# A change to a kernel

A Trainium2 kernel in raw Bass. Each change is traced through the code before it is run; then its result is given, and at the end why.

## The inputs

From the reference program:

~~~python
D_MODEL = 1024
BATCH = 1
SEQ = 256
DEPTH = 1
MLA_HEADS = 8
MLA_NOPE = 64
MLA_ROPE = 32
MLA_QK = MLA_NOPE + MLA_ROPE
MLA_V = 64
MLA_W = MLA_HEADS * MLA_V
MLA_Q_RANK = 256
MLA_KV_RANK = 128
ROPE_THETA = 10000.0
Q_BLOCK = 128
RWKV_HEADS = 8
RWKV_N = 64
RWKV_W = RWKV_HEADS * RWKV_N
DECAY_LORA = 64
AAA_LORA = 64
GATE_LORA = 128
MIX_W = MLA_W + RWKV_W
MLA_IN = MLA_Q_RANK + MLA_KV_RANK + MLA_ROPE
RWKV_IN = 3 * RWKV_W + DECAY_LORA + AAA_LORA + GATE_LORA
IN_W = MLA_IN + RWKV_IN
N_GROUPS = 4
EXPERTS_PER_GROUP = 8
N_EXPERTS = N_GROUPS * EXPERTS_PER_GROUP
TOP_K = 2
D_EXPERT = 256
NORM_EPS = 1e-6
LNX_EPS = 64e-5
DEPTH_2 = 2
A_HEADS = 8
A_NOPE = 64
A_ROPE = 32
A_KV_RANK = 128
A_V_DIM = 64
A_SCALE = (A_NOPE + A_ROPE) ** -0.5
IDX_HEADS = 8
IDX_DIM = 64
TOPK_MAX = 256
B_HEADS = 4
B_QK_DIM = 64
B_V_DIM = 2 * B_QK_DIM
C_HEADS = 16
C_GROUPS = 4
C_HPG = C_HEADS // C_GROUPS
C_DIM = 64
CMP_LEN = 32
CMP_STRIDE = 16
CMP_HIDDEN = 128
SEL_BLOCK = 64
SEL_TOPN = 16
def setup_inputs(seed=0):
    out = dict(first_inputs(seed))
    for name, value in second_inputs(seed + 1).items():
        if name != "x":
            out[name + "_2"] = value
    return out
def setup_inputs(seed=0):
    import zlib
    import numpy as np
    out = dict(_drawn_inputs(seed))
    spreads = {}
    factors = {'g_cq': 3.49,
     'rw_w2': 3.15,
     'rw_k_k': 4.184,
     'rw_k_a': 4.534,
     'rw_lnx_g': 2.893,
     'rw_lnx_b': 3.533,
     'b_group': 5.366,
     'b_expert': 4.38,
     'norm_mix_2': 5.955,
     'norm_ffn_2': 6.47,
     'norm_final_2': 8.102,
     'ev_kv_gain_2': 8.0,
     'ev_lambda_2': 7.837,
     'ev_subln_2': 8.0,
     'od_cmp_pe_2': 15.657}
    for name, (base, spread) in spreads.items():
        noise = np.random.default_rng([zlib.crc32(name.encode()), seed]).standard_normal(out[name].shape)
        drawn = base * np.exp(spread * noise) if base else spread * noise
        out[name] = __import__('jax').numpy.asarray(drawn.astype(out[name].dtype))
    for name, factor in factors.items():
        out[name] = (out[name] * factor).astype(out[name].dtype)
    return out
~~~

## The kernel

This version passes the check below. Parts that the changes do not touch are left out, as marked.

~~~python
import math
from collections import namedtuple
from contextlib import ExitStack
import numpy as np
import concourse.bass as bass
from concourse import mybir
ALU = mybir.AluOpType
ACT = mybir.ActivationFunctionType
AX_X = mybir.AxisListType.X
F32 = mybir.dt.float32
BF16 = mybir.dt.bfloat16
F16 = mybir.dt.float16
I32 = mybir.dt.int32
P = 128
SEQ = 256
TT = SEQ // P
D = 1024
# ... lines 18 to 34 left out
N_GROUPS, PER_GROUP = 4, 8
# ... lines 36 to 76 left out
    before = (i < j).astype(np.float32) - (i < half)
# ... lines 78 to 98 left out
class Link:
    def __init__(self, eng, sem, base=0):
        self.eng, self.sem, self.base, self.n = eng, sem, base, 0
    def __call__(self, ins):
# ... lines 103 to 108 stand in the diff
class Stage:
    def __init__(self, nc, name, names):
        self.nc, self.name, self.names = nc, name, names
    def __enter__(self):
# ... lines 113 to 137 left out
class Projection:
    NAMES = ["gain_in", "w0_in", "w1_in", "recips", "rstd", "normed", "turned", "high_T", "low_T", "hi_ready", "lo_ready", "product",
             "moved", "norm_link"]
    def __init__(self, nc, name, ctx, con, src, gain, w, tiles, y, first, late=None, rooms=None, ready=None):
# ... lines 142 to 151 left out
        self.sT_hi = big_sb("sT_hi", [P, KC, SEQ], F16)
# ... lines 153 to 156 left out
        self.pY = ctx.enter_context(nc.psum_tensor(f"{name}_pY", [P, 2, TT, 512], F32))
    def take(self, sems):
        (self.gain_in, w0_in, w1_in, self.recips, self.rstd, self.normed, self.turned, self.high_T, self.low_T, self.hi_ready,
         self.lo_ready, self.product, self.moved, self.norm_link) = sems
# ... lines 161 to 168 left out
    def high_part(self, act, k):
# ... lines 170 to 174 left out
        else:
            act.wait_ge(self.w_in[k % 2], 16 * (k // 2))
            act.wait_ge(self.product, k - 1)
# ... lines 178 to 184 left out
    def begin_act(self, act):
# ... lines 186 to 204 left out
        for c in range(KC):
            act.wait_ge(self.turned, c // 2 + 1)
            self.nc.scalar.activation(self.sT_hi[:, c, :], self.pT[:, c // 2, c % 2 * SEQ:(c % 2 + 1) * SEQ], ACT.Copy,
                                      scale=self.gcol[:, c:c + 1]).then_inc(self.high_T, 1)
        self.high_part(act, 1)
    def begin_dve(self, dve):
# ... lines 211 to 214 left out
        for c in range(KC):
            dve.wait_ge(self.high_T, c // 2 * 2 + 2)
            self.nc.vector.scalar_tensor_tensor(self.sT_lo[:, c, :], self.pT[:, c // 2, c % 2 * SEQ:(c % 2 + 1) * SEQ],
                                                self.gcol[:, c:c + 1], self.sT_hi[:, c, :], ALU.mult,
# ... lines 219 to 247 left out
    def multiply(self, pe, k):
        n, slot = self.tiles[k][1], k % 2
        pe.wait_ge(self.hi_ready, k + 1)
        if k >= 2:
            pe.wait_ge(self.moved, k - 1)
        for term, (x, w) in enumerate(((self.sT_hi, self.w_hi), (self.sT_lo, self.w_hi), (self.sT_hi, self.w_lo))):
            if term == 2:
                pe.wait_ge(self.lo_ready, k + 1)
            for t in range(TT):
                for c in range(KC):
                    if k == 0 and t == 0 and term < 2:
                        pe.wait_ge(self.low_T if term else self.high_T, c + 1)
                    ins = self.nc.tensor.matmul(self.pY[:, slot, t, 0:n], x[:, c, t * P:(t + 1) * P], w[:, slot, c, 0:n],
                                                start=(term == 0 and c == 0), stop=(term == 2 and c == KC - 1),
                                                skip_group_check=True)
        ins.then_inc(self.product, 1)
    def move(self, act, k):
        at, n = self.tiles[k]
        act.wait_ge(self.product, k + 1)
        self.nc.scalar.activation(self.y[:, :, at:at + n], self.pY[:, k % 2, :, 0:n], ACT.Copy,
                                  scale=1.0 / W_SCALE).then_inc(self.moved, 1)
LateInputs = namedtuple("LateInputs", "x_in identity_in tile_in early_set squared")
Kept = namedtuple("Kept", "gain pick crowded selects parts marks")
LateInputs = namedtuple("LateInputs", "x_in identity_in tile_in early_set squared")
Kept = namedtuple("Kept", "gain pick crowded selects parts marks")
def pair_of(wt, n):
    return wt[:, n].rearrange("p c n -> p (c n)")[:, 0:2 * D].rearrange("p (c n) -> p c n", c=2)
def out_swiglu(nc, name, con, oT, w_out, wt, pairs_in, gain, n_blocks, w_gate, w_up, w_down, x, xn, start=(), last=None):
# ... lines 276 to 278 left out
    with ExitStack() as ctx:
# ... lines 280 to 293 left out
        pY = ctx.enter_context(nc.psum_tensor(f"{name}_pY", [P, TT, D], F32))
# ... lines 295 to 298 left out
        with Stage(nc, name, ["pair2_in", "pair3_in", "gain_in", "wo_hi", "wo_lo", "out_done", "x_added", "x_squares", "x_recips", "x_roots",
# ... lines 300 to 318 left out
            with nc.Block(no_gpsimd_drain=True) as block:
# ... lines 320 to 412 left out
                def _(dve):
# ... lines 414 to 434 left out
                    def add_out(t, n, order):
                        own = x[:, t, n * 512:(n + 1) * 512]
                        dve.wait_ge(out_done, order)
                        nc.vector.scalar_tensor_tensor(own, pY[:, t, n * 512:(n + 1) * 512], 1.0 / W_SCALE, own, ALU.mult,
# ... lines 439 to 475 left out
                    def add_final(t):
                        for n in range(2):
                            own = x[:, t, n * 512:(n + 1) * 512]
                            dve.wait_ge(summed, 2 * t + n + 1)
                            nc.vector.scalar_tensor_tensor(own, pY[:, t, n * 512:(n + 1) * 512], 1.0 / W_SCALE, own, ALU.mult,
# ... lines 481 to 500 left out
                def _(pe):
                    T = nc.tensor
                    def project(t, c, n, term, first, last):
                        source, by = ((oT_hi, wo_hi), (oT_lo, wo_hi), (oT_hi, wo_lo))[term]
                        return T.matmul(pY[:, t, n * 512:(n + 1) * 512], source[:, c, t * P:(t + 1) * P], by[:, c, n * 512:(n + 1) * 512],
                                        start=first, stop=last, skip_group_check=True)
# ... lines 507 to 514 left out
                    def clear(t, n, order):
                        pe.wait_ge(x_added, order)
                        T.matmul(pY[:, t, n * 512:(n + 1) * 512], zeros[:, 0:P], zeros[:], start=True, stop=False, skip_group_check=True)
# ... lines 518 to 528 left out
                    def down_one(s, t, j, half, n, stop):
                        h, w = ((h_hi, wd_hi), (h_hi, wd_lo), (h_lo, wd_hi))[n]
                        at = j * SEQ + t * P
                        return T.matmul(pY[:, t, half * 512:(half + 1) * 512], h[:, s, at:at + P], w[:, s, j, half * 512:(half + 1) * 512],
                                        start=False, stop=stop, skip_group_check=True)
# ... lines 534 to 589 left out
def all_experts(nc, con, keep, w_gate, w_up, w_down, scratch, x, ring, slots, pB, sems, x_summed):
# ... lines 591 to 596 left out
    gain, ident16 = keep.gain, keep.marks[:, 0:P]
# ... lines 598 to 609 left out
    pY = pB[:, 4:8, :].rearrange("p (t h) n -> p t (h n)", t=TT)
# ... lines 611 to 667 left out
    def vector(dve):
# ... lines 669 to 698 left out
        nc.vector.tensor_scalar(wT[:], pY[0:N_EXPERTS, 0, 0:SEQ], 1.0 / W_SCALE, None, ALU.mult).then_inc(wT_out, 1)
# ... lines 700 to 705 left out
        for t, half in X_ORDER:
            own = slice(half * 512, (half + 1) * 512)
            nc.vector.scalar_tensor_tensor(x[:, t, own], pY[:, t, own], 1.0 / W_SCALE, x[:, t, own], ALU.mult, ALU.add)\
                .then_inc(x_summed, 1)
    def tensor(pe):
        def all_sums(start, stop):
            for t in range(TT):
                for h in range(2):
                    ins = nc.tensor.matmul(pY[:, t, h * 512:(h + 1) * 512], zeros[:, 0:P], zeros[:],
                                           start=start, stop=stop, skip_group_check=True)
# ... lines 716 to 727 left out
        def down(e, s, turn):
            pe.wait_ge(down_lo, e + 3)
            pe.wait_ge(hidden_lo, e + 1)
            for t in range(TT):
                for j in range(NJ):
                    at = j * SEQ + t * P
                    for h, w in ((h_hi, wd_hi), (h_hi, wd_lo), (h_lo, wd_hi)):
                        for half in range(2):
                            ins = nc.tensor.matmul(pY[:, t, half * 512:(half + 1) * 512],
                                                   h[:, s, at:at + P],
                                                   w[:, s, j, half * 512:(half + 1) * 512],
                                                   start=False, stop=False, skip_group_check=True)
# ... lines 740 to 742 left out
        for c in range(KC):
            for t in range(TT):
                for n, part in enumerate(keep.parts):
# ... lines 746 to 748 left out
        for t in range(TT):
            ins = nc.tensor.transpose(pY[0:N_EXPERTS, 0, t * P:(t + 1) * P], keep.pick[:, t].rearrange("p g e -> p (g e)"),
# ... lines 751 to 786 left out
def few_experts(nc, con, keep, views, slots, sources, x, h, y, room, small, pB, sems, x_summed, select):
# ... lines 788 to 791 left out
    gain, selects = keep.gain, keep.selects
    ident16 = keep.marks[:, 0:P]
# ... lines 794 to 799 left out
    pY = pB[:, 4:8, :].rearrange("p (t h) n -> p t h n", t=TT)
    GATED, UPPED, DOWNED = 1, 2, 3
    LAST = N_SETS - 1
    weight_sums = pY[:, 1, 1, 0:N_EXPERTS].rearrange("p (g e) -> p g e", e=GROUP)
# ... lines 804 to 815 left out
    def scalar(act):
        for g in range(N_SETS):
# ... lines 818 to 821 left out
            if g == 0:
                for b in range(4):
                    act.wait_ge(slots_turned, b + 1)
                    nc.scalar.activation(
                        into_tokens[:, 2 * b:2 * b + 2, :].rearrange("p g n -> p (g n)"),
                        pY[:, b // 2, b % 2, :], ACT.Copy).then_inc(slots_ready, 1)
# ... lines 828 to 838 left out
    def vector(dve):
# ... lines 840 to 847 left out
        def add_half(half):
            for t in range(TT):
                dve.wait_ge(summed, TT * half + t + 1)
                into = x[:, t, half * 512:(half + 1) * 512]
                nc.vector.tensor_tensor(into, into, pY[:, t, half, :], ALU.add).then_inc(x_summed, 1)
# ... lines 853 to 855 left out
        pick = keep.pick.rearrange("p t g e -> p t (g e)")
# ... lines 857 to 882 left out
    def tensor(pe):
        ident = con["identity"]
        def gather(g):
            for b in range(2):
                for c in range(4 * b, 4 * b + 4):
                    for t in range(TT):
                        for n, part in enumerate(keep.parts):
# ... lines 890 to 902 left out
        def turn_slots():
            for n in range(N_SETS):
                if n == N_SETS - 2:
                    pe.wait_ge(weighted, 1)
                for t in range(TT):
                    at = (n % 2) * SEQ + t * P
                    ins = nc.tensor.matmul(pY[:, n // 4, n // 2 % 2, at:at + P], selects[:, t, n * P:(n + 1) * P],
# ... lines 910 to 944 left out
        def scatter(g, half):
            pe.wait_ge((y_left, y_right)[half], g + 1)
            for t in range(TT):
                ins = nc.tensor.matmul(pY[:, t, half, :], into_tokens[:, g, t * P:(t + 1) * P], y[:, half * 512:(half + 1) * 512],
                                       start=(g == 0), stop=(g == LAST), skip_group_check=True)
# ... lines 950 to 1006 left out
FIRST_TILES = [(MLA_IN + 3 * RW_W, 256), (0, Q_RANK), (Q_RANK, KV_RANK + MLA_ROPE)] + \
# ... lines 1008 to 1010 left out
class FirstTiles:
    def __init__(self, stack, nc, ring, more, keep):
# ... lines 1013 to 1030 left out
        room = Room(keep)
# ... lines 1032 to 1034 left out
        self.rooms = {"xn": early, "w_hi": later, "w_lo": later, "sT_hi": later, "sT_lo": Room(keep[:, 2048:3072])}
        self.sT = tuple(Room(keep[:, n * 1024:(n + 1) * 1024]).take([P, KC, SEQ], F16) for n in range(2))
# ... lines 1037 to 1071 left out
def first_in(nc, con, x, w, m, wt, tokens, shift_in, low, marks, positions, identity, late):
    W0, A0, K_K = range(3)
    n_tiles = len(FIRST_TILES)
    shift_of = [0, 3, 4]
    scale = MLA_QK ** -0.5
    with ExitStack() as ctx:
        sb = lambda n, s, d=F32: ctx.enter_context(nc.sbuf_tensor("fi_" + n, s, d))
        pr = Projection(nc, "in1", ctx, con, x, w["g_mix"], w["w_in"], FIRST_TILES, m.feat, (wt, None), rooms=m.rooms)
# ... lines 1080 to 1099 left out
        with Stage(nc, "in1", Projection.NAMES + side) as sems:
# ... lines 1101 to 1122 left out
            with nc.Block(no_gpsimd_drain=True) as block:
                @block.sync
                def _(sp):
                    def shift(j):
                        sp.wait_ge(pr.moved, j + 1)
# ... lines 1128 to 1137 left out
                    for k in range(2, n_tiles):
# ... lines 1139 to 1143 left out
                    for j in range(n_tiles - 4, n_tiles):
                        shift(j)
                @block.gpsimd
                def _(pool):
# ... lines 1148 to 1150 left out
                    for n, (into, source) in enumerate(early):
                        nc.gpsimd.dma_start(into, source, allow_slow_non_contiguous=n == 0).then_inc(early_in, 16)
                    nc.gpsimd.dma_start(m.mu[:, lora_part:], mixing[:, lora_part:]).then_inc(mu_in, 16)
                    for into, source in rows:
                        nc.gpsimd.dma_start(into, source, allow_slow_non_contiguous=True).then_inc(rows_in, 16)
# ... lines 1156 to 1161 stand in the diff
                    pool.wait_ge(rest_in, 16 * len(rest))
                    link(nc.gpsimd.tensor_copy(low[:, 0, :], con["identity"]))
                    link(nc.gpsimd.tensor_copy(low[:, 1, :], con["diagonal"]))
                    link(nc.gpsimd.tensor_copy(marks[:, 0:P], con["identity"]))
                    link(nc.gpsimd.tensor_copy(marks[:, P:3 * P], con["counting"]))
                @block.scalar
                def _(act):
# ... lines 1169 to 1187 left out
                    for k in range(n_tiles):
                        if 1 <= k < n_tiles - 1:
# ... lines 1190 to 1241 left out
                def _(dve):
# ... lines 1243 to 1300 left out
                    for k in range(n_tiles):
                        if 1 <= k < n_tiles - 1:
# ... lines 1303 to 1310 left out
                        if k == 2:
                            dve.wait_ge(pr.moved, 2)
# ... lines 1313 to 1316 left out
                        if k == 3:
                            dve.wait_ge(pr.moved, 3)
# ... lines 1319 to 1366 left out
                def _(pe):
                    ident = con["identity"]
                    T = nc.tensor
                    def lora(t):
                        for which, bank in ((W0, (2, 1)[t]), (A0, (3, 2)[t])):
                            T.matmul(sc[:, bank, :], con["counting"][0:1, P:2 * P], m.row[0:1, which, :], start=True, stop=False,
                                     skip_group_check=True)
                        pe.wait_ge(lora_out, 1)
                        T.matmul(sc[:, (2, 1)[t], :], loraT[0:64, t, 0, :], m.lora[0:64, 0, :], start=False, stop=True,
                                 skip_group_check=True)
                        T.matmul(sc[:, (3, 2)[t], :], loraT[64:P, t, 0, :], m.lora[64:P, 0, :], start=False, stop=True,
                                 skip_group_check=True).then_inc(lora_done, 1)
# ... lines 1379 to 1385 left out
                    for k in range(n_tiles):
                        pr.multiply(pe, k)
                        if k == 2:
                            pe.wait_ge(pr.low_T, KC)
                            pe.wait_ge(pr.moved, 2)
# ... lines 1391 to 1394 left out
                        if k == 3:
# ... lines 1396 to 1404 left out
                            pe.wait_ge(pr.moved, 3)
# ... lines 1406 to 1431 left out
                            ins.then_inc(k_made, 1)
                        if k == 7:
                            pe.wait_ge(v_out, 1)
                            for u in range(PAIR_UNITS):
                                for t in range(TT):
# ... lines 1437 to 1442 stand in the diff
            "xt_half", "half_done", "half_out", "last_done", "final_x", "cleared", "r_done", "rhs_ready", "u_done", "u_ready",
            "z_done", "z_ready", "y_done", "recips", "y_roots", "vlink"]
TAIL_NAMES = ["router_in", "gains_made", "wo0_in", "wo1_in", "wo_hi", "wo_lo", "mla_scaled", "rw_done", "mix_turned", "sT_hi_out", "sT_lo_out",
              "out_done", "x_added", "x_squares", "x_recips", "x_roots", "normed", "xn_turned", "xT_left", "xT_right", "routed",
              "centred", "gap", "gate_exps", "experts_chosen", "counted", "xn_hi", "xn_lo", "flag_set", "x_summed", "end_squares", "end_recips",
              "end_roots"]
V_LEVELS = 2
def first_mix(nc, con, m, out, low, shifted, x, wt, w, ring, views, slots, expert, h, scratch, keep, start):
# ... lines 1451 to 1458 left out
    with ExitStack() as ctx:
# ... lines 1460 to 1471 left out
        pB = ctx.enter_context(nc.psum_tensor("rw_pB", [P, 8, 512], F32))
        wide = lambda n: work[:, n * TT * RW_W:(n + 1) * TT * RW_W].rearrange("p (t n) -> p t n", t=TT)
        decay, undo, before, tmp = (wide(n) for n in range(4))
# ... lines 1475 to 1491 left out
        P_BANK, O_BANK = (0, 1), (2, 3)
# ... lines 1493 to 1504 left out
        sT_hi, sT_lo = m.sT
# ... lines 1506 to 1514 left out
        xn_hi16, xn_lo16 = keep.parts
# ... lines 1516 to 1524 left out
        with Stage(nc, "rw", RW_NAMES + TAIL_NAMES + ["few_" + n for n in FEW_NAMES] + ["moe_" + n for n in MOE_NAMES]) as sems:
# ... lines 1526 to 1533 left out
            def select(t, lo, hi):
# ... lines 1535 to 1539 left out
                return nc.vector.tensor_tensor(keep.selects[:, tiles, lo * CAP:hi * CAP].rearrange(kinds[1], n=CAP),
                                               at_place[:, tiles, lo:hi].unsqueeze(len(shape) - 1).broadcast_to(shape),
                                               ids.broadcast_to(shape), ALU.is_equal)
            few = few_experts(nc, con, keep, views, slots, expert, x, h, few_y[:], Room(m.spare), small, pB, few_sems, x_summed, select)
            every_expert = all_experts(nc, con, keep, *expert, scratch, x, ring, slots, pB, moe_sems, x_summed)
            def if_few(eng):
                eng.wait_ge(flag_set, 1)
                return eng.value_load(keep.crowded[:], min_val=0, max_val=1)
            (heads_turned, k_out, qr_out, v_scaled, scored, least, exped, probs_turned, probs_left, probs_right, summed, placed,
             mla_squares, mla_recips, mla_roots, v_mixed, kk_recips, kk_roots,
             sums, ends, exps, carried, fed, turned, out_a, small_done, small_out, off_v, off_p, x_new, xt_new, w_done,
             w_out, x_done, pair_done, pair_out, masked, xt_half, half_done, half_out, last_done, final_x, cleared, r_done,
             rhs_ready, u_done, u_ready, z_done, z_ready, y_done, recips, y_roots, vlink) = sems
            with nc.Block(no_gpsimd_drain=True) as block:
                @block.sync
                def _(sp):
# ... lines 1556 to 1563 left out
                    sp.dma_start(keep.gain[:], cols(w["g_ffn"])).then_inc(router_in, 16)
# ... lines 1565 to 1608 left out
                def _(pe):
# ... lines 1610 to 1674 left out
                    def read_v(t, bank, which, stop):
                        for h in range(RW_H):
                            ins = T.matmul(pB[:, bank, hs(h)], AEBF[:, t * RW_H + h, which * P:(which + 1) * P], v[:, t, hs(h)],
                                           start=(h == 0), stop=stop, skip_group_check=True)
                        return ins
                    def from_state(bank, which):
                        for j in range(HP):
                            ins = T.matmul(pB[:, bank, j * P:(j + 1) * P], turned4[:, HP + j, which * P:(which + 1) * P], Z[:, j, :],
                                           start=False, stop=True, skip_group_check=True)
# ... lines 1684 to 1688 left out
                    def read_u(t):
                        for h in range(RW_H):
                            ins = T.matmul(pB[:, Y_BANK[t], hs(h)], AEBF[:, t * RW_H + h, P:2 * P], U[:, t, hs(h)],
                                           start=False, stop=True, skip_group_check=True)
                        ins.then_inc(y_done, 1)
                    def score(u):
# ... lines 1695 to 1697 left out
                        for i in range(2):
                            own = into[:, i, 0:NCOL].rearrange("p (a k) -> p a k", k=P)[:, 0:3:2, :]
                            T.matmul(own, low[:, 0, :], low[:, 1, :].unsqueeze(1).broadcast_to([P, 2, P]), start=True, stop=False,
                                     skip_group_check=True)
                        for t, c0, nk in SPAN:
                            for i in range(2):
                                T.matmul(into[:, i, c0:c0 + nk], m.qnT[half(i), u, t * P:(t + 1) * P], m.knT[half(i), u, 0:nk],
                                         start=False, stop=False, skip_group_check=True)
                        for t, c0, nk in SPAN:
                            for i in range(2):
                                group, h = divmod(2 * u + i, 4)
                                own = slice(32 * h, 32 * h + 32)
                                ins = T.matmul(into[:, i, c0:c0 + nk], m.qrT[own, group, t * P:(t + 1) * P], m.krT[own, group, 0:nk],
                                               start=False, stop=True, skip_group_check=True)
# ... lines 1712 to 1722 left out
                    def add_values(u):
# ... lines 1724 to 1729 left out
                        for n, (t, kb) in enumerate(((0, 0), (1, 0), (1, 1))):
                            for i in range(2):
                                at = t * P + i * MLA_V
                                ins = T.matmul(pB[:, O_BANK[u % 2], at:at + MLA_V], ET[:, u % 2, i, n * P:(n + 1) * P],
                                               m.v[:, kb, u * P + i * MLA_V:u * P + (i + 1) * MLA_V], start=(n == 0 and i == 0),
                                               stop=(n != 1), skip_group_check=True)
# ... lines 1736 to 1747 left out
                    for bank, at in ((Z_DECAY, 0), (Z_RATE, P)):
                        for t in range(TT):
# ... lines 1750 to 1754 left out
                            for h in range(t * HP // 2, (t + 1) * HP // 2):
                                for n in range(TT):
                                    ins = T.matmul(ends_at[:, h:h + 1], sig[:, n, h * P:(h + 1) * P], con["decay_ends"][:, n:n + 1],
                                                   start=(n == 0), stop=(n == TT - 1), skip_group_check=True)
                    ins.then_inc(ends, 1)
                    pe.wait_ge(k_out, 2)
                    pe.wait_ge(qr_out, 1)
# ... lines 1762 to 1772 stand in the diff
                    add_values(PAIR_UNITS - 1)
                    pe.wait_ge(placed, PAIR_UNITS)
                    turn(0)
                    pe.wait_ge(out_a, HP)
# ... lines 1777 to 1799 left out
                    for j in range(HP):
                        ms = slice(j * P, (j + 1) * P)
                        T.matmul(pB[:, S_BANK, ms], kd[:, 0, ms], v[:, 0, ms], start=(j == 0), stop=False, skip_group_check=True)
# ... lines 1803 to 1806 left out
                    for j in range(HP):
                        ms = slice(j * P, (j + 1) * P)
                        ins = T.matmul(pB[:, S_BANK, ms], bd[:, 0, ms], U[:, 0, ms], start=False, stop=True, skip_group_check=True)
# ... lines 1810 to 1832 left out
                    def multiply(t, c, half_no, term, first, last):
                        source, by = ((sT_hi, m.wo_hi), (sT_lo, m.wo_hi), (sT_hi, m.wo_lo))[term]
                        return T.matmul(pB[:, O_HALVES[t][half_no], :], source[:, c, t * P:(t + 1) * P],
                                        by[c][:, half_no * 512:(half_no + 1) * 512], start=first, stop=last, skip_group_check=True)
# ... lines 1837 to 1879 left out
                    earlier, every = keep.marks[:, P:2 * P], keep.marks[:, 2 * P:3 * P]
# ... lines 1881 to 1885 left out
                                           stop=(i == len(terms) - 1))
                    ins.then_inc(counted, 1)
                    held = if_few(pe)
                    with pe.If(held < 1):
# ... lines 1890 to 1895 stand in the diff
                    def exps_of(u):
                        act.wait_ge(least, u + 1)
                        if u >= 2:
                            act.wait_ge(probs_turned, u - 1)
# ... lines 1900 to 1906 left out
                    def right(u):
                        act.wait_ge(probs_turned, u + 1)
                        if u >= 2:
                            act.wait_ge(summed, u - 1)
                        copy(ET[:, u % 2, 1, :], pB[:, P_BANK[1], 0:NCOL]).then_inc(probs_right, 1)
                    def decays(t):
                        act.wait_ge(sums, TT + t + 1)
                        nc.scalar.activation(decay[:, t, :], pB[:, Z_DECAY[t], :], ACT.Exp, scale=-DECAY).then_inc(exps, 1)
                        nc.scalar.activation(undo[:, t, :], pB[:, Z_DECAY[t], :], ACT.Exp, scale=DECAY).then_inc(exps, 1)
                        nc.scalar.activation(before[:, t, :], pB[:, Z_RATE[t], :], ACT.Exp, scale=-DECAY).then_inc(exps, 1)
# ... lines 1917 to 1927 left out
                    copy(m.qrT.rearrange("p u n -> p (u n)"), pB[:, QR_BANK, :], -scale).then_inc(qr_out, 1)
                    act.wait_ge(ends, 1)
                    nc.scalar.activation(carry[:], ends_at, ACT.Exp, scale=-DECAY).then_inc(carried, 1)
                    decays(0)
                    decays(1)
# ... lines 1933 to 1941 stand in the diff
                            copy(A64[:, t].rearrange("p (m e) c -> p m e c", e=2)[:, :, e, :], small_of(t, e)).then_inc(small_out, 1)
                    for u in range(HP):
                        act.wait_ge(turned, u + 1)
                        copy(turned4[:, u, :], pB[:, TURN_BANKS[u], :]).then_inc(out_a, 1)
                    small(0)
# ... lines 1947 to 1994 left out
                    def high_T(t, n, order):
                        act.wait_ge(mix_turned, order)
                        copy(quad(sT_hi, t, n), chunks(turned_bank[t, n])).then_inc(sT_hi_out, 1)
# ... lines 1998 to 2047 left out
                def _(dve):
# ... lines 2049 to 2119 left out
                    def place(u):
# ... lines 2121 to 2124 left out
                        vec.tensor_tensor(out[:, :, u * P:(u + 1) * P].rearrange("p t (i d) -> p t i d", i=2),
                                          pB[:, O_BANK[at], 0:2 * P].rearrange("p (t i d) -> p t i d", t=TT, i=2),
                                          rden[:, u].unsqueeze(3).broadcast_to(shape), ALU.mult).then_inc(placed, 1)
                    def feed(t):
                        dve.wait_ge(exps, 3 * (t + 1))
                        vec.tensor_tensor(rd[:, t], r[:, t], decay[:, t], ALU.mult)
                        vec.tensor_tensor(kkd[:, t], kkd[:, t], before[:, t], ALU.mult)
                        vec.tensor_tensor(bd[:, t], bd[:, t], undo[:, t], ALU.mult)
                        link(vec.tensor_tensor(kd[:, t], k[:, t], undo[:, t], ALU.mult))
                        dve.sem_inc(fed, 1)
# ... lines 2135 to 2148 left out
                    smallest(1)
                    for u in range(PAIR_UNITS):
                        if u + 2 < PAIR_UNITS:
                            smallest(u + 2)
# ... lines 2153 to 2161 stand in the diff
                    vec.tensor_scalar(wo_gain[:], m.mla_gain, W_SCALE, None, ALU.mult).then_inc(gains_made, 1)
                    start_small(0)
                    start_small(1)
                    for n in range(1, V_LEVELS):
# ... lines 2166 to 2214 left out
                    def low_T(t, n, order):
                        dve.wait_ge(sT_hi_out, order)
                        vec.scalar_tensor_tensor(quad(sT_lo, t, n), chunks(turned_bank[t, n]), 1.0, quad(sT_hi, t, n), ALU.mult,
# ... lines 2218 to 2262 left out
                    groups, pick = logits[:, :, 0:N_GROUPS], keep.pick
# ... lines 2264 to 2282 left out
                    vec.tensor_scalar(keep.crowded[:], fullest[0:1, :], float(CAP), None, ALU.is_gt).then_inc(flag_set, 1)
# ... lines 2284 to 2304 left out
EVEN_TILES = [(768, 248), (1016, 248), (1264, 248), (512, 256), (0, 256), (256, 256)] + \
# ... lines 2306 to 2314 left out
def even_in(nc, con, x, xn, norm, w_in, y, first, e, low, kv_gain, w_uk, w_uv, lam, subln):
    n_tiles = len(EVEN_TILES)
    with ExitStack() as ctx:
        sb = lambda n, s: ctx.enter_context(nc.sbuf_tensor("ei_" + n, s, F32))
        pr = Projection(nc, "in2", ctx, con, x, norm, w_in, EVEN_TILES, y, first, ready=xn)
# ... lines 2320 to 2334 left out
        with Stage(nc, "in2", Projection.NAMES + side) as sems:
# ... lines 2336 to 2339 left out
            with nc.Block(no_gpsimd_drain=True) as block:
# ... lines 2341 to 2344 left out
                def _(pool):
# ... lines 2346 to 2354 left out
                    pool.wait_ge(pr.moved, 8)
                    rope(link, nc.gpsimd, part(1512, 8, 64), r64, tmpg)
                    pool.sem_inc(qb_roped, 1)
                    pool.wait_ge(pr.moved, 10)
# ... lines 2359 to 2361 left out
                def _(act):
# ... lines 2363 to 2365 left out
                    for k in range(n_tiles):
                        if 1 <= k < n_tiles - 1:
# ... lines 2368 to 2424 left out
                def _(dve):
# ... lines 2426 to 2442 left out
                    for k in range(n_tiles):
                        if 1 <= k < n_tiles - 1:
                            pr.low_part(dve, k + 1)
                        if k == 1:
                            dve.wait_ge(pr.moved, 1)
# ... lines 2448 to 2461 left out
                        if k == 3:
                            dve.wait_ge(pr.moved, 3)
# ... lines 2464 to 2469 left out
                        if k == 5:
                            dve.wait_ge(pr.moved, 4)
# ... lines 2472 to 2484 left out
                def _(pe):
# ... lines 2486 to 2492 left out
                    for k in range(n_tiles):
# ... lines 2494 to 2553 left out
def even_attention(nc, con, y, e, low, outT, start):
    units = 8
    with ExitStack() as ctx:
# ... lines 2557 to 2570 left out
        with Stage(nc, "ea", ["less_ready", "rooted", "spread_out", "sums", "lam_exps", "scored", "least", "exped", "weighed", "probs_turned", "probs_left",
# ... lines 2572 to 2575 left out
            with nc.Block(no_gpsimd_drain=True) as block:
# ... lines 2577 to 2581 left out
                def _(act):
                    def exps(u):
# ... lines 2584 to 2592 left out
                    def right(u):
                        act.wait_ge(probs_turned, u + 1)
                        if u >= 2:
                            act.wait_ge(summed, u - 1)
                        nc.scalar.activation(ET[:, u % 2, 1, :], pT[:, 1, 0:NCOL], ACT.Copy).then_inc(probs_right, 1)
# ... lines 2598 to 2603 left out
                    exps(0)
                    exps(1)
                    for u in range(units):
                        if u + 2 < units:
                            exps(u + 2)
# ... lines 2609 to 2613 left out
                        if not is_diff(u):
                            right(u)
# ... lines 2616 to 2689 left out
                def _(pe):
                    ident = con["identity"]
                    def score(u):
# ... lines 2693 to 2695 left out
                        for i in range(2):
                            if is_diff(u):
                                into = pS[:, at, i, 0:NCOL].rearrange("p (a k) -> p a k", k=P)[:, 0:3:2, :]
                                nc.tensor.matmul(into, low[:, 0, :], low[:, 1, :].unsqueeze(1).broadcast_to([P, 2, P]),
                                                 start=True, stop=False, skip_group_check=True)
                            else:
                                nc.tensor.matmul(pS[:, at, i, 0:NCOL], low[:, 0, :], e.chosen[:], start=True, stop=False,
                                                 skip_group_check=True)
                        qT, kT, n = (e.qbT, e.kbT, u) if is_diff(u) else (e.qnT, e.knT, u - 4)
                        for t, c0, nk in SPAN:
                            for i in range(2):
                                own = slice(i * 64, (i + 1) * 64)
                                ins = nc.tensor.matmul(pS[:, at, i, c0:c0 + nk], qT[own, n, t * P:(t + 1) * P],
                                                       kT[own, n, 0:nk], start=False, stop=is_diff(u), skip_group_check=True)
                        if not is_diff(u):
                            for t, c0, nk in SPAN:
                                for i in range(2):
                                    group, h = divmod(2 * n + i, 4)
                                    own = slice(32 * h, 32 * h + 32)
                                    ins = nc.tensor.matmul(pS[:, at, i, c0:c0 + nk], e.qrT[own, group, t * P:(t + 1) * P],
                                                           e.krT[own, 0:nk], start=False, stop=True, skip_group_check=True)
# ... lines 2717 to 2727 left out
                    def add_values(u):
# ... lines 2729 to 2736 left out
                        for kb, c0, nq in ((0, 0, SEQ), (1, P, P)):
                            if is_diff(u):
                                ins = nc.tensor.matmul(pO[:, u % 2, c0:c0 + nq], y[:, kb, 2536 + u * P:2536 + (u + 1) * P],
                                                       ET[:, u % 2, 0, kb * SEQ:kb * SEQ + nq], start=(kb == 0),
                                                       stop=(kb == 1), skip_group_check=True)
                            else:
                                for i in range(2):
                                    own = slice(i * 64, (i + 1) * 64)
                                    at = (u - 4) * P + i * 64
                                    ins = nc.tensor.matmul(pO[own, u % 2, c0:c0 + nq], e.v[:, kb, at:at + 64],
                                                           ET[:, u % 2, i, kb * SEQ:kb * SEQ + nq], start=(kb == 0),
                                                           stop=(kb == 1), skip_group_check=True)
# ... lines 2749 to 2751 left out
                    for u in range(units):
# ... lines 2753 to 2755 left out
                        if u == 6:
                            pe.wait_ge(squared, 1)
                            pe.wait_ge(exped, 7)
                            for n in range(8):
                                ins = nc.tensor.matmul(pS[:, 0, 0, n:n + 1], sq[:, n // 2, n % 2 * P:(n % 2 + 1) * P],
                                                       con["counting"][:, P:P + 1], start=True, stop=True,
                                                       skip_group_check=True)
# ... lines 2763 to 2773 left out
ODD_TILES = [(1024, 256), (1280, 256), (0, 256), (256, 256), (512, 256), (768, 256), (1536, 256), (2048, 256),
# ... lines 2775 to 2783 left out
def odd_in(nc, con, x, norm, w_in, y, first, o, pe_emb, w1, w2):
    n_tiles = len(ODD_TILES)
    n_cols = C_G * PER_G + 1
    with ExitStack() as ctx:
        sb = lambda n, s: ctx.enter_context(nc.sbuf_tensor("oi_" + n, s, F32))
        pr = Projection(nc, "in3", ctx, con, x, norm, w_in, ODD_TILES, y, first)
# ... lines 2790 to 2801 left out
        with Stage(nc, "in3", Projection.NAMES + side) as sems:
# ... lines 2803 to 2806 left out
            with nc.Block(no_gpsimd_drain=True) as block:
# ... lines 2808 to 2811 left out
                def _(pool):
# ... lines 2813 to 2822 left out
                    pool.wait_ge(pr.moved, 7)
                    rope(link, nc.gpsimd, part(1536), r64, tmpg)
                    pool.sem_inc(ks_roped, 1)
                    pool.wait_ge(pr.moved, 8)
# ... lines 2827 to 2829 left out
                def _(act):
# ... lines 2831 to 2836 left out
                    for k in range(n_tiles):
                        if 1 <= k < n_tiles - 1:
                            pr.high_part(act, k + 1)
                        if k == 2:
                            act.wait_ge(pr.moved, 2)
# ... lines 2842 to 2880 left out
                def _(dve):
                    link = Link(dve, vlink)
                    pr.begin_dve(dve)
                    for k in range(n_tiles):
                        if 1 <= k < n_tiles - 1:
                            pr.low_part(dve, k + 1)
                        if k == 1:
                            dve.wait_ge(pr.moved, 1)
# ... lines 2889 to 2897 left out
                        if 3 <= k <= 6:
                            dve.wait_ge(pr.moved, k)
# ... lines 2900 to 2917 left out
                def _(pe):
# ... lines 2919 to 2927 left out
                    for k in range(n_tiles):
# ... lines 2929 to 2971 left out
def sparse_attention(nc, con, y, o, low, outT, start):
# ... lines 2973 to 2975 left out
    with ExitStack() as ctx:
# ... lines 2977 to 2995 left out
        with Stage(nc, "nsa", ["scored", "least", "exped", "weighed", "probs_turned",
# ... lines 2997 to 3000 left out
            with nc.Block(no_gpsimd_drain=True) as block:
# ... lines 3002 to 3006 left out
                def _(act):
                    def exps(u):
# ... lines 3009 to 3018 left out
                    def right(u):
                        act.wait_ge(probs_turned, u + 1)
                        if u >= 2:
                            act.wait_ge(summed, u - 1)
                        nc.scalar.activation(ET[:, u % 2, 1, :], pT[:, 1, 0:NCOL], ACT.Copy).then_inc(probs_right, 1)
# ... lines 3024 to 3027 left out
                    exps(0)
                    exps(1)
                    for u in range(units):
# ... lines 3031 to 3034 left out
                        if u + 2 < units:
                            exps(u + 2)
                        if u >= 3 and u % 2:
                            high((u - 3) // 2)
                        right(u)
# ... lines 3040 to 3116 left out
                def _(pe):
                    ident = con["identity"]
                    def score(u):
# ... lines 3120 to 3122 left out
                        for i in range(2):
                            into = pS[:, u % 2, i, 0:NCOL].rearrange("p (a k) -> p a k", k=P)[:, 0:3:2, :]
                            nc.tensor.matmul(into, low[:, 0, :], low[:, 1, :].unsqueeze(1).broadcast_to([P, 2, P]),
                                             start=True, stop=False, skip_group_check=True)
                        for t, c0, nk in SPAN:
                            for i in range(2):
                                own = slice(i * C_DIM, (i + 1) * C_DIM)
                                ins = nc.tensor.matmul(pS[:, u % 2, i, c0:c0 + nk], qT[own, n, t * P:(t + 1) * P],
                                                       kT[own, b, n // per_group, 0:nk], start=False, stop=True,
                                                       skip_group_check=True)
# ... lines 3133 to 3165 left out
                    for n in range(PAIRS):
                        for t in range(TT):
                            at = (t * PAIRS + n) * 2 * CMP_KEYS
                            ins = nc.tensor.matmul(pT[:, 0, at:at + 2 * CMP_KEYS], qT[:, n, t * P:(t + 1) * P],
                                                   kcT[:, n // per_group].rearrange("p i k -> p (i k)"), start=True, stop=True,
                                                   skip_group_check=True)
# ... lines 3172 to 3190 left out
def hybrid_kernel(nc, a, out):
# ... lines 3192 to 3195 left out
    scratch = nc.dram_tensor("expert_rows", [N_EXPERTS, SEQ], F32, kind="Internal").ap()
    with ExitStack() as ctx:
# ... lines 3198 to 3204 left out
        low = ctx.enter_context(nc.sbuf_tensor("low", [P, 2, P], BF16))
# ... lines 3206 to 3213 left out
        with ExitStack() as inner:
            sbi = lambda n, s, d=F32: inner.enter_context(nc.sbuf_tensor(n, s, d))
# ... lines 3216 to 3221 left out
            marks = sbi("marks", [P, 3 * P], F16)
            keep = Kept(sbi("moe_gain", [P, KC]), sbi("pick", [P, TT, N_GROUPS, PER_GROUP]), sbi("crowded", [1, 1], I32), selects, parts, marks)
            with ExitStack() as few:
# ... lines 3225 to 3229 left out
                with ExitStack() as layer1:
# ... lines 3231 to 3236 left out
                    first_mix(nc, con | more, m, mix, low, (arrived_of["shift"], 4 * 3 * 16), x, wt, w, ring, views, slots, expert, h,
                              scratch, keep, start=tile_loads("in2", w["ev_w_in_2"], EVEN_TILES))
# ... lines 3239 to 3252 left out
        with ExitStack() as odd:
            mixT = tuple(odd.enter_context(nc.sbuf_tensor(f"mixT_{n}", [P, PAIRS, SEQ], F16)) for n in ("hi", "lo"))
            with ExitStack() as inner:
                sbi = lambda n, s, d=F32: inner.enter_context(nc.sbuf_tensor(n, s, d))
# ... lines 3257 to 3287 left out
~~~

## The check

Each version is built for the chip and then run in the instruction-level simulator with its race detector on. The run must end, and the outputs must be finite and agree with the reference within bounds. A version can fail by a data race, a semaphore race, a deadlock, NaN or inf, wrong values, a read of memory that it has not written, or a refusal by the build. The simulator fills memory that was never written with NaN and refuses most reads of bytes that still belong to an earlier tile.

## Change 1, to the kernel above

~~~diff
--- before.py
+++ after.py
@@ -103,6 +103,9 @@
         self.n += 1
         ins.then_inc(self.sem, 1)
         self.eng.wait_ge(self.sem, self.base + self.n)
+def stream(pe, into, still, moving, n):
+    for _ in range(n):
+        pe.matmul(into, still, moving, start=True, stop=True, skip_group_check=True)
 def wait_alone(eng, passed, sem, value):
     eng.wait_ge(sem, value)
     eng.sem_inc(passed, 1)
@@ -1156,6 +1159,7 @@
                     pool.wait_ge(mixed, 1)
                     for into, source in more:
                         nc.gpsimd.dma_start(into, source, allow_slow_non_contiguous=True).then_inc(more_in, 16)
+                    pool.wait_ge(pr.product, 5)
                     for into, source in rest:
                         nc.gpsimd.dma_start(into, source, allow_slow_non_contiguous=True).then_inc(rest_in, 16)
                     pool.wait_ge(identity_in, 16)
@@ -1437,6 +1441,8 @@
                                     at = u % 2 * SEQ + t * P
                                     ins = T.transpose(sc[:, 1 + u // 2, at:at + P], m.qn[:, t, u * P:(u + 1) * P], ident)
                             ins.then_inc(qn_turned, 1)
+                    pe.wait_ge(pr.moved, n_tiles - 1)
+                    stream(T, pr.pY[:, 1, 0, :].rearrange("p (c s) -> p c s", s=SEQ), pr.sT_hi[:, 0, 0:P], pr.sT_hi[:, 0:2, :], 11)
 RW_NAMES = ["heads_turned", "k_out", "qr_out", "v_scaled", "scored", "least", "exped", "probs_turned", "probs_left",
             "probs_right", "summed", "placed", "mla_squares", "mla_recips", "mla_roots", "v_mixed", "kk_recips", "kk_roots", "sums", "ends", "exps", "carried", "fed", "turned", "out_a", "small_done",
             "small_out", "off_v", "off_p", "x_new", "xt_new", "w_done", "w_out", "x_done", "pair_done", "pair_out", "masked",
@@ -1762,11 +1768,12 @@
                     score(0)
                     pe.wait_ge(carried, 1)
                     score(1)
+                    pe.wait_ge(exps, 6)
+                    stream(T, pB[:, O_BANK[1], :].rearrange("p (a k) -> p a k", k=P), low[:, 0, :],
+                           low[:, 1, :].unsqueeze(1).broadcast_to([P, 4, P]), 6)
                     for u in range(PAIR_UNITS):
                         if u + 2 < PAIR_UNITS:
                             score(u + 2)
-                        if u == 0:
-                            pe.wait_ge(exps, 6)
                         turn_probs(u)
                         if u > 0:
                             add_values(u - 1)
@@ -1890,6 +1897,7 @@
                         few.tensor(pe)
                     with pe.If(held > 0):
                         every_expert.tensor(pe)
+                    stream(T, pB[:, 0, 0:3 * P], keep.marks[:, 0:P], keep.marks[:], 15)
                 @block.scalar
                 def _(act):
                     copy = lambda o, i, scale=1.0: nc.scalar.activation(o, i, ACT.Copy, scale=scale)
@@ -1933,9 +1941,9 @@
                     exps_of(0)
                     exps_of(1)
                     for u in range(PAIR_UNITS):
+                        right(u)
                         if u + 2 < PAIR_UNITS:
                             exps_of(u + 2)
-                        right(u)
                     def small(t):
                         act.wait_ge(small_done, t + 1)
                         for e in range(2):
@@ -2153,9 +2161,10 @@
                         left(u)
                         if u > 0:
                             place(u - 1)
-                        if 0 < u <= TT:
-                            feed(u - 1)
+                        if u == 1:
+                            feed(0)
                     place(PAIR_UNITS - 1)
+                    feed(1)
                     dve.wait_ge(router_in, 5 * 16)
                     for lo, n, part_of in ((0, N_GROUPS, router[:, 0, :, 0:N_GROUPS]), (N_GROUPS, N_EXPERTS, router[:, 1])):
                         vec.tensor_tensor(router_g[:, :, lo:lo + n], part_of, keep.gain[:].unsqueeze(2).broadcast_to([P, KC, n]), ALU.mult)
~~~

### Trace

1. The diff in order.
 - `stream(pe, into, still, moving, n)`: new helper, n matmuls with `start=True, stop=True`.
 - `first_in` Pool: `pool.wait_ge(pr.product, 5)` before the `rest` DMAs.
 - `first_in` PE: after the tile loop, a wait on `pr.moved` for `n_tiles - 1`, then 11 matmuls into `pY[:, 1, 0, :]` from `sT_hi`.
 - `first_mix` PE: `exps` 6 is awaited before the loop over u, not inside it; 6 matmuls go into bank `O_BANK[1]` = 3 from `low`.
 - `first_mix` PE end: 15 matmuls into `pB[:, 0, 0:384]` from `keep.marks`.
 - `first_mix` ACT: `right(u)` goes before `exps_of(u + 2)`.
 - `first_mix` DVE: `feed(1)` moves from u = 2 to after `place(PAIR_UNITS - 1)`.

2. Operands of the three streams. The first output is [128, 2, 256], 512 fp32, one 2 KiB bank; stationary is [128, 128] F16, moving [128, 2, 256] F16. The second output is [128, 4, 128], again one bank, with `low` BF16 on both sides and the broadcast on the moving side, as `score` uses it. The third is 384 columns, 1536 bytes, `marks` F16 [128, 384]. The Trainium skill limits a matmul output to one bank and 512 columns, and all three fit. No allocation grows.

3. Pool wait. Can `product` reach 5 without `rest`? `multiply(pe, k)` increments `product` once per k, so 5 follows `multiply(4)`. `multiply(k)` waits on `hi_ready`, `lo_ready`, for k == 0 on `high_T` and `low_T` and, for k >= 2, `moved` k - 1. None names `rest_in` in the printed lines. The Pool's own reader of `rest` is `pool.wait_ge(rest_in, 16 * len(rest))`, which follows the issue.

4. Does another engine need `rest` before `product` 5? The Pool copies `con["diagonal"]` and `con["counting"]` after `rest_in`, which suggests that the first is among the `rest` loads. PE's `lora(t)` reads `con["counting"][0:1, P:2 * P]`. If `lora` ran under k == 3 behind a `rest_in` wait, `product` would stand at 4 and a cycle would close; under k >= 4, `multiply(4)` has already been issued. The call sites lie in omitted lines. The printed k == 2 and k == 3 blocks wait on `moved` 2 and 3, and `lora` also needs `lora_out`, a later product of mixing and transposition. This stays the one place not closed by print.

5. First stream. FIRST_TILES has 3 tiles plus 1536 remaining RWKV columns, which at 256 each is 6 tiles, so n_tiles = 9. Slot 1 holds tiles 1, 3, 5, 7. `move(act, 7)` raises `moved` to 8 on completion of its read of `pY[:, 1]`, and the new wait is for 8. Tile 8 lies in slot 0, other banks, so ACT's `move(8)` may run beside the stream. Could the wait hang? ACT's `move(7)` needs `product` 8, long issued, and the k == 7 transposes with `qn_turned` are issued before `multiply(8)`. Nothing that PE owes stands after the stream. `pY` takes 4 banks; `sc` uses indices up to 3 and its first use waits for `low_T` KC, which points to `pT`'s banks.

6. The stream's `sT_hi` reads. PE itself read the same bytes in `multiply(8)`. Could some engine overwrite `sT_hi` after `product` 9, inside this block? Its room is `later`; the printed writers in the tail include the Pool's copies to `low` and `marks`, both separately allocated. A shared writer after the last tile is not printed. The end of the Block separates the next stage.

7. Second stream. Bank 3 belongs to add_values for odd u. Does anything still read it? The former wait on `exps` 6 ahead of `turn_probs(0)` protected banks that decay data occupied; `decays` increments three times per t, so 6 means all reads of `Z_DECAY` and `Z_RATE` have completed. `k_out` 2, `qr_out` 1 and `carried` 1 were awaited before. The next user is `add_values(1)`, at u = 2, with `start=True` on its first matmul; PE matmuls complete in program order, so the zero region is cleared afresh. Scores need banks beside `P_BANK` and `O_BANK`.

8. The earlier `exps` wait. `score(2)` now follows it. ACT issues the carry activation, `decays(0)`, `decays(1)` and only then `exps_of(0)`; `decays` wait on `sums`, which PE work precedes. No need for `score(2)` arises, so no cycle.

9. ACT reorder with PAIR_UNITS = 4. `exps_of(0)` and `exps_of(1)` are done first. u = 0: `right(0)` needs `probs_turned` 1; PE gives it after `score(2)` and `turn_probs(0)`, whose exponentials exist. Then `exps_of(2)` needs `least` 3 and `probs_turned` 1; DVE's `smallest(2)` precedes `left(0)`. u = 1: `right(1)` needs `probs_turned` 2, from exponential 1, present. Then `exps_of(3)`. u = 2: `right(2)` needs `probs_turned` 3, from `exps_of(2)`, and `summed` 1 from `add_values(0)`, issued at PE's u = 1. u = 3: `turn_probs(3)` needs `exps_of(3)`, issued before `right(2)`. No engine waits on something behind itself. `ET` slot reuse keeps its `summed` wait inside `right`.

10. `feed(1)`. `fed` still reaches 1, then 2, and `Link` waits follow DVE's program order. PE's `turn(0)` and the `S_BANK` products read tile 0, fed at u = 1. `place(3)` needs `add_values(3)`, which comes before PE's wait on `placed` 4, so DVE reaches `feed(1)` without PE passing that wait. Did tile 1 readers lean on `placed` 4 instead of `fed` 2? That guard is omitted; `fed` counts tiles separately, with a link ahead of each increment.

11. Third stream. Bank 0 may hold gate results. In the few path, PE's final `scatter` waits for `y_left` and `y_right`, which depend on the last set's data. In the other, `down` waits for `hidden_lo` e + 1, so the last hidden values have been formed. `pY` is `pB[:, 4:8]`, so the final sums that DVE reads into `x` share no bank with bank 0. The `marks` tile outlives the stage.

12. The streams' outputs are never read, and each bank is freed by a completed read. The riskiest new access is the bank 3 stream, closed by `pe.wait_ge(exps, 6)`. The residual doubt is the delayed `rest` load against `lora`. No fault is established; a pass is forecast.

Verdict before the run: it passes the check (chance of passing: 73 in 100).

### Result

The version passed the check. It also gave the right result on a Trainium2 chip.

## Why change 1 passed

A near version failed with a data race:

~~~text
PsumBankConflict: PSUM bank conflict (core 0): PE WRITE(rw_pB) and the earlier Activation READ(rw_pB) both use PSUM bank 3, partitions 0-31, and nothing orders them: the earlier instruction is Activation instruction #77 and engine PE is only synchronized with Activation instructions through #71.
Prior Instruction I-4149 : ACT Activation out=[dt.float32@ring_set+2560:[[32768, 128], [1, 512]]] in=[dt.float32@rw_pB_set+1536:[[4096, 128], [1, 512]], 0, -0.6065306597126334, 0] func=ActivationFunctionType.Exp  update:S[rw_exps]++1
[cut]
~~~

From that version to this one:

~~~diff
--- before.py
+++ after.py
@@ -1769,4 +1769,5 @@
                     pe.wait_ge(carried, 1)
                     score(1)
+                    pe.wait_ge(exps, 6)
                     stream(T, pB[:, O_BANK[1], :].rearrange("p (a k) -> p a k", k=P), low[:, 0, :],
                            low[:, 1, :].unsqueeze(1).broadcast_to([P, 4, P]), 6)
@@ -1774,6 +1775,4 @@
                         if u + 2 < PAIR_UNITS:
                             score(u + 2)
-                        if u == 0:
-                            pe.wait_ge(exps, 6)
                         turn_probs(u)
                         if u > 0:
~~~

The most exposed place is the stream into bank `O_BANK[1]`, which is 3 by `P_BANK, O_BANK = (0, 1), (2, 3)`. Before the PE reaches it, ACT may still be in `decays(0)` and `decays(1)`, whose six Exp activations each raise `exps` once and read the `Z_DECAY` and `Z_RATE` banks. `pe.wait_ge(carried, 1)` covers only the activation ahead of them.

The near version differs in one line's place: `pe.wait_ge(exps, 6)` stood inside the loop, after the stream. Its message names a PE write and an earlier Activation read of bank 3, offset 1536 = 3 × 512. The read is instruction #77, while PE is synchronized only through #71. That gap is six instructions, the number of Exps. #71 is likely the `carry` activation. The negative scale and `update:S[rw_exps]++1` fit #77 as `before` for t = 1, the sixth Exp.

In this version the wait stands before the stream, so all six reads have completed. In the kernel before the change there was no stream here, and the wait at u = 0 came ahead of `turn_probs(0)`.

The rule comes from the message and from the Trainium skill's PSUM page: two engines must not use one bank and quadrant at once, whatever the data is for. The near version on a chip: not run.

The trace in hindsight. The forecast was right. Step 7 decided it: it names bank 3 and counts three `exps` increments per t, so 6 for two; step 12 closes on `pe.wait_ge(exps, 6)`, the line the near version had too late. Step 8 then checks that the earlier wait makes no cycle. 

Step 4 left open whether holding the `rest` loads until `product` 5 could form a cycle with `lora`, whose call sites are left out; the completed run settles that it does not. Steps 6, 10 and 11 leaned on left-out lines for later writers and guards; the run reported no race there. The tile count of 9 in step 5 and `PAIR_UNITS` = 4 in step 9 are inferred, since their definitions are left out.

To carry over. When filler matmuls are added into a PSUM bank, find every other engine's last read of that bank and check that a wait covering all of those reads stands before the first added matmul, not merely before the bank's next useful write.
